# A change to a kernel

A Trainium2 kernel in Tile. Each change is traced through the code before it is run; then its result is given, and at the end why.

## The inputs

From the reference program:

~~~python
D_MODEL = 1024
BATCH = 1
SEQ = 512
DEPTH = 2
HEAD_DIM = 64
A_GROUPS = ((128, 1), (512, 4), (2048, 16))
A_HEADS_PER_GROUP = 4
A_HEADS = A_HEADS_PER_GROUP * len(A_GROUPS)
A_WIDTH = A_HEADS * HEAD_DIM
B_HEADS = D_MODEL // HEAD_DIM
B_WIDTH = B_HEADS * HEAD_DIM
N_A = DEPTH // 2
N_B = DEPTH - N_A
D_FF = 2816
CONV_W = 3
ROPE_DIM = HEAD_DIM // 4
ROPE_THETA = 500000.0
BLK = 128
EPS = 1e-6
NEG = -1e30
kernel_name = "yoco_dilated_fox_convffn_trunk"
_drawn_inputs = setup_inputs
def setup_inputs(seed: int = 0) -> dict:
    key = jax.random.key(seed)
    ks = jax.random.split(key, 14)
    def nrm(k, shape, fan_in):
        return jax.random.normal(k, shape, jnp.float32) * fan_in ** -0.5
    return {
        "x": jax.random.normal(ks[0], (BATCH, SEQ, D_MODEL), jnp.float32),
        "norm_gains": 1.0 + 0.05 * jax.random.normal(ks[1], (DEPTH, 4, D_MODEL), jnp.float32),
        "w_qkv_a": nrm(ks[2], (N_A, D_MODEL, 3 * A_WIDTH), D_MODEL),
        "w_o_a": nrm(ks[3], (N_A, A_WIDTH, D_MODEL), A_WIDTH),
        "w_q_b": nrm(ks[4], (N_B, D_MODEL, B_WIDTH), D_MODEL),
        "w_o_b": nrm(ks[5], (N_B, B_WIDTH, D_MODEL), B_WIDTH),
        "kv_norm": 1.0 + 0.05 * jax.random.normal(ks[6], (D_MODEL,), jnp.float32),
        "w_kvf": nrm(ks[7], (D_MODEL, 2 * B_WIDTH + B_HEADS), D_MODEL),
        "b_f": 3.0 + 0.5 * jax.random.normal(ks[8], (B_HEADS,), jnp.float32),
        "w_up": nrm(ks[9], (DEPTH, D_MODEL, 2 * D_FF), D_MODEL),
        "conv_w": nrm(ks[10], (DEPTH, CONV_W, 2 * D_FF), CONV_W),
        "conv_b": 0.01 * jax.random.normal(ks[11], (DEPTH, 2 * D_FF), jnp.float32),
        "w_down": nrm(ks[12], (DEPTH, D_FF, D_MODEL), D_FF),
    }
def setup_inputs(seed=0):
    import zlib
    import numpy as np
    out = dict(_drawn_inputs(seed))
    spreads = {}
    factors = {'conv_b': 4.734}
    for name, (base, spread) in spreads.items():
        noise = np.random.default_rng([zlib.crc32(name.encode()), seed]).standard_normal(out[name].shape)
        drawn = base * np.exp(spread * noise) if base else spread * noise
        out[name] = __import__('jax').numpy.asarray(drawn.astype(out[name].dtype))
    for name, factor in factors.items():
        out[name] = (out[name] * factor).astype(out[name].dtype)
    return out
~~~

## The kernel

This version passes the check below. Parts that the changes do not touch are left out, as marked.

~~~python
from contextlib import ExitStack
from itertools import chain
import concourse.bass as bass
import concourse.tile as tile
from concourse import mybir
from concourse.masks import make_identity
from concourse._compat import with_exitstack
F32 = mybir.dt.float32
F32R = mybir.dt.float32r
BF16 = mybir.dt.bfloat16
AF = mybir.ActivationFunctionType
ALU = mybir.AluOpType
D = 1024
T = 512
NB = 4
KD = D // 128
HD = 64
DFF = 2816
NF = DFF // 128
# ... lines 20 to 27 stand in the diff
    def __init__(self, nc, new_raw, new_pair, pieces):
        self.nc, self.new_raw, self.new_pair, self.pieces = nc, new_raw, new_pair, pieces
        self.ahead, self.ahead_dma = 4, 2
        self.scales = {}
        self.raw, self.ready, self.half_done = {}, {}, []
        self.n_dma = self.n_split = self.n_get = 0
    def load(self, n):
        while self.n_dma < min(n, len(self.pieces)):
            raw = self.new_raw(self.n_dma)
            for dst, src in self.pieces[self.n_dma](raw):
                self.nc.sync.dma_start(dst, src)
            self.raw[self.n_dma] = raw
            self.n_dma += 1
    def high(self, minus=False):
        if self.n_split < len(self.pieces):
            self.load(self.n_split + 1 + self.ahead_dma)
            raw, pair = self.raw.pop(self.n_split), self.new_pair()
            scales = self.scales.get(self.n_split)
            if scales is None:
                self.nc.scalar.copy(pair[:, 0], raw)
            else:
                for i, g in enumerate(scales):
                    s = slice(i * 1024 // len(scales), (i + 1) * 1024 // len(scales))
                    self.nc.scalar.activation(pair[:, 0, s], raw[:, s], AF.Identity, scale=g)
            self.half_done.append((raw, pair))
            if minus:
                self.minus()
    def minus(self):
        raw, pair = self.half_done[-1]
        self.nc.scalar.activation(pair[:, 1], raw, AF.Copy, scale=-1.0)
    def low(self):
        if self.half_done:
            raw, pair = self.half_done.pop()
            scales = self.scales.get(self.n_split)
            if scales is None:
                self.nc.vector.tensor_tensor(pair[:, 1], raw, pair[:, 0].bitcast(F32), ALU.subtract)
            else:
                for i, g in enumerate(scales):
                    s = slice(i * 1024 // len(scales), (i + 1) * 1024 // len(scales))
                    self.nc.vector.scalar_tensor_tensor(pair[:, 1, s], raw[:, s], g, pair[:, 0, s].bitcast(F32),
                                                        ALU.mult, ALU.subtract)
            self.ready[self.n_split] = (pair[:, 0], pair[:, 1])
            self.n_split += 1
    def take(self, k):
        self.load(self.n_split + k + self.ahead_dma)
        raws = [self.raw.pop(self.n_split + i) for i in range(k)]
        self.n_split += k
        return raws
    def low_added(self):
        if self.half_done:
            raw, pair = self.half_done.pop()
# ... lines 79 to 81 left out
    def high_added(self):
        self.high(True)
        self.low_added()
# ... lines 85 to 88 left out
    def get(self):
        self.n_get += 1
        self.split(self.n_get + self.ahead - 1)
        return self.ready.pop(self.n_get - 1)
@with_exitstack
def trunk_kernel(ctx, tc, x, norm_gains, w_qkv_a, w_o_a, w_q_b, w_o_b, kv_norm, w_kvf, b_f,
                 w_up, conv_w, conv_b, w_down, rope, out):
# ... lines 96 to 99 left out
    p4 = ctx.enter_context(tc.tile_pool(name="p4", bufs=10))
    p2 = ctx.enter_context(tc.tile_pool(name="p2", bufs=8))
    sml = ctx.enter_context(tc.tile_pool(name="sml", bufs=6))
    psp = ctx.enter_context(tc.tile_pool(name="psp", bufs=8, space=bass.MemoryType.PSUM))
    def t8(shape, dt=F32, name="t8"):
        return p8.tile(shape, dt, tag="t8", name=name)
    def t4(shape, dt=F32, name="t4"):
        return p4.tile(shape, dt, tag="t4", name=name)
    def t2(shape, dt=F32, name="t2"):
        return p2.tile(shape, dt, tag="t2", name=name)
    def bank(shape, name="bank"):
        return psp.tile(shape, F32, tag="ps", name=name)
# ... lines 112 to 114 left out
    def cols(w, k0, nk, c0, nc_):
        return w[k0 * 128:(k0 + nk) * 128, c0:c0 + nc_].rearrange("(k p) c -> p k c", p=128)
    wqkv = w_qkv_a[0]
    pieces = []
    def add(f):
        pieces.append(f)
    for g in range(3):
        for s in range(4):
            def f(raw, g=g, s=s):
                v = raw.rearrange("p (k t c) -> p k t c", k=2, t=2)
                src = wqkv.rearrange("(k p) (t c) -> p k t c", p=128, c=256)
                return [(v[:, k], src[:, 2 * s + k, g:g + 4:3, :]) for k in range(2)]
            add(f)
        if g == 0:
            for s in range(2):
                add(lambda raw, s=s: [(raw.rearrange("p (k c) -> p k c", k=4),
                                       cols(wqkv, 4 * s, 4, 1536, 256))])
    for s in range(4):
        add(lambda raw, s=s: [(raw.rearrange("p (k c) -> p k c", k=2), cols(wqkv, 2 * s, 2, 1792, 512))])
    def add_rows(w, chunks):
        for kc in chunks:
# ... lines 136 to 146 stand in the diff
            add(lambda raw, j=j: [(raw, dT[l][j, :, 512:1536])])
        add_rows(w_down[l], range(1, NF, 2))
    add_rows(w_o_a[0], range(6))
    add_ffn(0)
    for hf in range(2):
        for s in range(4):
            add(lambda raw, hf=hf, s=s: [(raw.rearrange("p (k c) -> p k c", k=2),
                                          cols(w_kvf, 2 * s, 2, 1024 + hf * 512, 512))])
            if hf == 1 and s == 0:
                add_cols(w_q_b[0], 0)
        if hf == 0:
            for c in range(8):
                add_cols(w_kvf, c * 128)
    for c in range(1, 8):
        add_cols(w_q_b[0], c * 128)
# ... lines 162 to 164 left out
    def new_raw(n):
        if n >= 6:
            return t4([128, 1024], name="wraw")
        if n % 2 == 0:
            early.append(t8([128, 2, 1024], name="wearly"))
        return early[-1][:, n % 2]
    W = Weights(nc, new_raw, lambda: t8([128, 2, 1024], F32R, name="w"), pieces)
# ... lines 172 to 175 left out
    def load_gain(src, name):
        t = t4([128, D], name=name)
        sp.dma_start(t, bass.AP(tensor=src.tensor, offset=src.offset, ap=[[0, 128], [1, D]]))
        return t
# ... lines 180 to 182 left out
    sp.dma_start(g_row, norm_gains[0, 0].rearrange("(k p) -> k p", p=128))
    zero = t2([128, 512], BF16, name="zero")
    dve.memset(zero, 0.0)
    warm = bank([128, 512], name="warm")
# ... lines 187 to 221 left out
    same = cst.tile([128, 4], F32, name="same")
    def mm3(o, ah, al, bh, bl, first, last, shared=False):
# ... lines 224 to 226 left out
    def rstd_h(b, between=None):
# ... lines 228 to 231 left out
        act.activation(sd, ss, AF.Sqrt, bias=eps_t)
# ... lines 233 to 245 left out
    class Mix:
        def __init__(self, gain):
            self.gain, self.st = gain, {}
# ... lines 249 to 263 left out
        def add(self, b, parts=(slice(0, D),), done=None):
            _, m, sd, _ = self.st.pop(b)
            r = small(1, "rs")
            dve.reciprocal(r, sd)
            for s in parts:
                dve.scalar_tensor_tensor(h[:, b, s], m[:, s], r, h[:, b, s], ALU.mult, ALU.add)
                if done is not None:
                    done(s)
# ... lines 272 to 275 left out
    def transpose_in(b, xn, xT, between=None):
# ... lines 277 to 296 left out
    ALL, LO, HI = slice(0, 512), slice(0, 256), slice(256, 512)
    class Proj:
        def __init__(self, KC, R, get_act):
            self.KC, self.R, self.get_act = KC, R, get_act
            self.w, self.banks, self.done = {}, {}, set()
# ... lines 302 to 317 left out
        def finish(self, bd, ahead, hook=None):
# ... lines 319 to 339 left out
    class Boundary:
        order = (0, 1, 2, 3)
        narrow = False
        def __init__(self, gain_mix, gain_next, name):
            self.mix, self.gain_next, self.name = Mix(gain_mix), gain_next, name
            self.xn, self.r = {}, {}
            self.xT = None
# ... lines 347 to 363 left out
    class SharedBoundary(Boundary):
        order = (2, 3, 0, 1)
        def __init__(self, gain_mix, gains, name):
            super().__init__(gain_mix, None, name)
            self.gains = gains
# ... lines 369 to 410 left out
    class Final:
        order = (2, 3, 0, 1)
        narrow = True
        def __init__(self, gain_mix):
            self.mix = Mix(gain_mix)
        def out(self, b):
            self.mix.add(b, H2, lambda s: sp.dma_start(outv[b * 128:(b + 1) * 128, s], h[:, b, s]))
        def half(self, i, n, hf, o):
            self.mix.half(self.order[i], n, hf, o)
            if n:
                self.out(self.order[i])
        def part(self, b, n, o, c0):
            self.mix.part(b, n, o, slice(c0, c0 + o.shape[-1]), n == 2)
            if n == 2:
                self.out(b)
    def first_products(bd, n):
        bd.norm(3)
        outs = [bank([128, T], name="first") for _ in range(n)]
        ws = []
        for i, o in enumerate(outs):
            ws.append(W.get())
            feat_mm(ws[i], bd.xT, o, LO)
            if i == 0:
                bd.transpose(2)
            if i == 2:
                bd.transpose(3)
        for w, o in zip(ws, outs):
            feat_mm(w, bd.xT, o, HI)
        return outs
    def load_conv(l):
        rows = t2([44, 4, 128], name="cv_rows")
# ... lines 442 to 445 left out
    def conv_columns(rows):
        pc = bank([128, 4, 44], name="cv_ps")
        for j in range(4):
            pe.transpose(pc[:, j, :], rows[:, j, :], ident[:44, :44])
        cp = sml.tile([128, 4, 44], F32, tag="conv", name="conv", bufs=1)
        dve.tensor_copy(cp, pc)
        return cp
    def down_sums(pairs, place, queue, lag, behind):
        live, n = [], len(pairs)
        for i in range(n + lag + behind):
            if i < n:
                l, j = pairs[i]
                a, b = place()
                live.append((a, b))
# ... lines 460 to 463 left out
            if 0 <= i - lag < n:
                a, b = live[i - lag]
                dve.tensor_tensor(a[:, 0:512], a[:, 512:1024], a[:, 0:512], ALU.subtract)
                dve.tensor_tensor(a[:, 512:1024], b[:, 0:512], a[:, 512:1024], ALU.subtract)
                dve.tensor_tensor(b[:, 0:512], b[:, 0:512], a[:, 0:512], ALU.subtract)
                dve.tensor_tensor(b[:, 512:1024], b[:, 512:1024], b[:, 0:512], ALU.subtract)
            i -= lag + behind
            if i >= 0:
                l, j = pairs[i]
                for q, t in enumerate(live[i]):
                    queue.dma_start(dT[l][j, :, q * 1024:q * 1024 + 1024], t)
            yield
    def in_one():
        t = t8([128, 2, 1024], name="dsums")
        return t[:, 0], t[:, 1]
    def in_two():
        return [t4([128, 1024], name="dsums") for _ in range(2)]
    def ffn(l, bd, cp, nxt, ahead):
# ... lines 482 to 513 stand in the diff
            v = [t8([128, 4, T], name=f"xsum{i}") for i in range(2)]
            for i in range(2):
                pool.tensor_tensor(v[i], xT[0][i].bitcast(F32), xT[1][i].bitcast(F32), ALU.add)
            yield
            dve.tensor_tensor(v[0][:, :, LO], v[0][:, :, HI], v[0][:, :, LO], ALU.subtract)
            dve.tensor_tensor(v[0][:, :, HI], v[1][:, :, HI], v[0][:, :, HI], ALU.subtract)
            yield
            dve.tensor_tensor(v[1][:, :, HI], v[1][:, :, HI], v[0][:, :, LO], ALU.subtract)
            dve.tensor_tensor(v[1][:, :, LO], v[1][:, :, LO], v[1][:, :, HI], ALU.subtract)
            yield
            for X, src in ((XA, v[0]), (XB, v[1])):
                X += [t8([128, 4, T], F32R, name="xsh"), t8([128, 4, T], F32R, name="xsl")]
                for k in (0, 2):
# ... lines 527 to 593 stand in the diff
        def pair_load(j):
            if j < ND:
                acts[j] = k = t8([128, 1024], name="dact")
                sp.dma_start(k[:, 0:512], hD[2 * j])
                sp.dma_start(k[:, s2_], hD[2 * j + 1, :, 256:512])
        def pair_sums(j):
            pair_load(j + 1)
            k = acts[j]
            dve.tensor_tensor(k[:, s3_], k[:, a11], k[:, s1_], ALU.subtract)
            dve.tensor_tensor(k[:, s1_], k[:, s1_], k[:, s2_], ALU.add)
            dve.tensor_tensor(k[:, s2_], k[:, s1_], k[:, a11], ALU.subtract)
            pool.dma_start(sD[j], k[:, s2_])
        def pair_highs(j):
            raws[j] = [*W.take(2), acts.pop(j)]
            one[j] = [t8([128, 2, 1024], F32R, name="w") for _ in range(3)]
            for w, r in zip(one[j], raws[j]):
                act.copy(w[:, 0], r)
        def pair_lows(j):
            for w, r in zip(one[j], raws.pop(j)):
                dve.tensor_tensor(w[:, 1], r, w[:, 0].bitcast(F32), ALU.subtract)
        def load_two(j):
            if j < ND:
                later2[j] = k, r4 = t4([128, 768], name="dact2"), t2([128, 512], name="dt4")
# ... lines 617 to 619 left out
        def pair_two(j):
            if j >= ND:
                return
            r1, = W.take(1)
            load_two(j + 1)
            k, r4 = later2.pop(j)
            w, ac = t8([128, 2, 1024], F32R, name="w"), t8([128, 2048], F32R, name="w")
            t4l = t2([128, 512], F32R, name="dt4l")
            act.copy(w[:, 0], r1)
            dve.tensor_tensor(k[:, 0:256], k[:, 256:512], k[:, 0:256], ALU.subtract)
            act.copy(ac[:, 1536:2048], r4)
            act.copy(ac[:, 0:768], k)
            dve.tensor_tensor(w[:, 1], r1, w[:, 0].bitcast(F32), ALU.subtract)
            dve.tensor_tensor(t4l, r4, ac[:, 1536:2048].bitcast(F32), ALU.subtract)
            dve.tensor_tensor(ac[:, 768:1536], k, ac[:, 0:768].bitcast(F32), ALU.subtract)
# ... lines 635 to 637 left out
        def product_of(o, a, q, w, c, bp, first=False):
# ... lines 639 to 662 left out
        def p_1(j, bp):
            p_11(j, bp)
            p_12(j, bp)
        def run(steps):
            for _ in steps:
                pass
        def down(nxt, ahead):
# ... lines 670 to 697 left out
            last = range(ND - LAST, ND)
            for j in range(2, ND - 2):
                for bp in range(2):
                    p_21(j, bp)
                if 2 <= j - 2 < ND - LAST - 2:
                    p_1(j - 2, 0)
                    p_1(j - 2, 1)
                    two.pop(j - 2)
                pair_two(j + 3)
            W.n_get += 3 * ND
            for i, b in enumerate(nxt.order):
                if ahead and i < 3:
                    W.split(W.n_split + 1)
                if b >= 2:
                    nxt.half(i, 0, 1, db[b, 1])
                    for j in range(ND - 2, ND):
                        p_21(j, b - 2)
                    nxt.half(i, 1, 0, db[b, 0])
                    for bp in range(2):
                        p_1(last[0] - 2 + i, bp)
                    if ahead and i == 1:
                        W.split(W.n_split + 1)
                    continue
                narrow = nxt.narrow and i == NB - 1
                for j in last:
                    p_11(j, b, slice(0, 256) if narrow else slice(0, 512))
                if narrow:
                    nxt.part(b, 0, db[b, 0][:, 0:256], 0)
                else:
                    nxt.half(i, 0, 0, db[b, 0])
                for j in last:
                    p_12(j, b)
                if not narrow:
                    nxt.half(i, 1, 1, db[b, 1])
                    continue
                nxt.part(b, 1, db[b, 1], 512)
                for j in last:
                    p_11(j, b, slice(256, 512))
                nxt.part(b, 2, db[b, 0][:, 256:512], 256)
        def half_mm(o, w, x, s, start):
            for k in range(4):
                mm3(o, w[:, 0, k, :], w[:, 1, k, :], x[0][:, k, s], x[1][:, k, s], start and k == 0, k == 3, True)
        def up(w, o, kcs):
            wh, wl = (t.rearrange("p (k c) -> p k c", k=8) for t in w)
            for kc in kcs:
                bh, bl = xs(xT, kc, ALL)
                mm3(o, wh[:, kc, :], wl[:, kc, :], bh, bl, kc == 0, kc == KD - 1)
        base = W.n_get
        first = first_products(bd, 4)
# ... lines 747 to 858 stand in the diff
    st0 = sml.tile([128, 4, 8], F32, tag="st0", name="st0", bufs=1)
    st = sml.tile([128, 3, 4, 8], F32, tag="st", name="st", bufs=1)
    xT = new_xT("xa")
    xP = new_xT("xp")
    rt = sml.tile([128, 2, 4], F32, tag="rt", name="rt", bufs=1)
    rd = tc.dram_tile([T], F32, name="rd")
    def rstd0(b):
        ss, sd = small(1, "s1"), small(1, "sd")
        junk = t2([128, D], BF16, name="junk")
        act.activation(junk, h[:, b, :], AF.Square, scale=1.0 / 32, accum_out=ss)
        act.activation(sd, ss, AF.Sqrt, bias=eps_t)
# ... lines 870 to 877 left out
    def reorder(*blocks):
        for i in range(2):
            for b in blocks:
                for part in range(2):
                    src = by_fourth(xT[part][i][:, :, b * 128:b * 128 + 128])
                    dst = xP[part][i].rearrange("p k (r l) -> p k r l", r=4)[:, :, :, b * 32:b * 32 + 32]
                    pool.tensor_copy(dst, src.bitcast(F32))
    def ax(g, b, kc):
        return xs(xP if g else xT, kc, slice(b * 128, b * 128 + 128))
    qks, qkT, PT, V = {}, {}, {}, {}
    def qk_post(g, b, o):
        if b == 0:
            qks[g] = t8([128, 4, 8, HD], name=f"qk{g}")
        qk = qks[g][:, b]
        act.activation(qk.rearrange("p a d -> p (a d)"), o, AF.Identity, scale=factor(g, b))
        tu = t2([128, 2, 8, 16], name="tu")
# ... lines 894 to 897 left out
        pool.tensor_tensor(tu[:, 0], qk[:, :, 0:16], c2, ALU.mult)
        pool.tensor_tensor(tu[:, 1, :, 0:8], qk[:, :, 8:16], s_lo, ALU.mult)
        pool.tensor_tensor(tu[:, 1, :, 8:16], qk[:, :, 0:8], s_hi, ALU.mult)
# ... lines 901 to 910 left out
    def softmax(g, b, hd, s, mask, p):
        keep = st[:, g, b] if g else st0[:, b]
        dve.tensor_tensor_reduce(p, s, mask, -0.125, BIG, ALU.add, ALU.min, keep[:, hd:hd + 1])
        act.activation(p, p, AF.Exp, bias=keep[:, hd:hd + 1], scale=-1.0, accum_out=keep[:, 4 + hd:5 + hd])
# ... lines 915 to 1008 left out
    def v_proj0(between):
        banks = []
# ... lines 1011 to 1029 left out
    W.ahead = 1
# ... lines 1031 to 1103 left out
    W.ahead = 4
# ... lines 1105 to 1109 left out
    def wide_proj(g, name, post, between):
        banks = [bank([128, T], name=name) for _ in range(4)]
# ... lines 1112 to 1143 left out
    W.ahead = 3
# ... lines 1145 to 1165 left out
    grow = t2([16, 128], name="g_rows")
    sp.dma_start(grow[0:8, :], kv_norm.rearrange("(k p) -> k p", p=128))
    sp.dma_start(grow[8:16, :], norm_gains[1, 0].rearrange("(k p) -> k p", p=128))
    gcol = sml.tile([128, 16], F32, tag="gcol", name="gcol", bufs=1)
    cp = []
    def late():
        combine(2, 0)
        combine(2, 1)
        cp.append(conv_columns(rows))
        pg = bank([128, 16], name="g_ps")
        pe.transpose(pg, grow, ident[:16, :16])
        dve.tensor_copy(gcol, pg)
    bd = Boundary(load_gain(norm_gains[0, 1], "gain01"), load_gain(norm_gains[0, 2], "gain02"), "xb")
    Proj(6, 4, lambda kc: (OT[kc // 2][:, 0, kc % 2, :], OT[kc // 2][:, 1, kc % 2, :])).finish(bd, 4, late)
    wf = t2([128, 8, 16], name="wf")
    sp.dma_start(wf, w_kvf[:, 2048:2064].rearrange("(k p) c -> p k c", p=128))
    wfp = sml.tile([128, 8, 48], F32R, tag="wfp", name="wfp", bufs=1)
    dve.memset(wfp[:, :, 16:32].bitcast(F32), 0.0)
    dve.tensor_copy(wfp[:, :, 0:16], wf)
    dve.tensor_tensor(wfp[:, :, 32:48], wf, wfp[:, :, 0:16].bitcast(F32), ALU.subtract)
    bfc = sml.tile([16, 1], F32, tag="bfc", name="bfc", bufs=1)
    sp.dma_start(bfc, b_f.rearrange("(p o) -> p o", o=1))
    bd2 = SharedBoundary(load_gain(norm_gains[0, 3], "gain03"), gcol, "xk")
    ffn(0, bd, cp[0], bd2, 4)
    kst = {}
    def halves(hh):
        own = slice(64 * hh, 64 * hh + 64)
        return own, slice(64 - 64 * hh, 128 - 64 * hh)
    def keys(c):
        o = bank([128, T], name="k_ps")
        feat_mm(W.get(), bd2.xT, o, ALL)
        if c % 2 == 0:
            kst[c // 2] = t8([128, 4, T], F32R, name=f"kst{c // 2}")
        ts = [kst[(2 * c + hh) // 4][:, (2 * c + hh) % 4, :] for hh in range(2)]
        for hh in range(2):
            own, _ = halves(hh)
            act.copy(ts[hh][own], o[own])
        for hh in range(2):
            own, other = halves(hh)
            dve.tensor_tensor(ts[hh][other], o[own], ts[hh][own].bitcast(F32), ALU.subtract)
    c8 = t2([16, T], name="c8")
    def gates():
        fo = bank([48, T], name="f_ps")
        for kc in range(KD):
            for part in range(2):
                pe.matmul(fo, wfp[:, kc, :], xs(bd2.xT, kc, ALL)[part], start=kc + part == 0,
                          stop=kc + part == KD)
        z = t2([16, T], name="z")
        act.activation(z, fo[0:16], AF.Identity, bias=bfc)
        dve.tensor_tensor(z, fo[32:48], z, ALU.add)
        yield
        u = t2([16, T], name="u")
        e = t2([16, T], name="e")
        dve.tensor_scalar(u, z, -1.0, None, ALU.mult)
        dve.tensor_tensor(u, u, z, ALU.min)
        act.activation(e, u, AF.Exp)
        yield
        dve.tensor_scalar(u, e, 1.0, None, ALU.add)
        dve.scalar_tensor_tensor(e, u, -1.0, e, ALU.add, ALU.subtract)
        dve.tensor_scalar(z, z, 0.0, None, ALU.min)
        lg = t2([16, T], name="lg")
        act.activation(lg, u, AF.Ln)
        dve.reciprocal(u, u)
        yield
        dve.tensor_tensor(e, e, u, ALU.mult)
        dve.tensor_tensor(lg, lg, e, ALU.subtract)
        dve.tensor_tensor(z, z, lg, ALU.subtract)
        dve.memset(u, 1.0)
        yield
        dve.tensor_tensor_scan(c8, u, z, 0.0, ALU.mult, ALU.add)
        dve.tensor_scalar(c8, c8, 8.0, None, ALU.mult)
# ... lines 1237 to 1251 left out
    first, second = bd2.order[:2], bd2.order[2:]
    gate = gates()
    banks = {b: bank([128, 512], name="v_ps") for b in bd2.order}
    wv = []
    W.ahead = 1
# ... lines 1257 to 1290 left out
    def q_high(j):
# ... lines 1292 to 1295 left out
        for hh in range(2):
            own, _ = halves(hh)
# ... lines 1298 to 1328 left out
    banks = [bank([128, 512], name="v_ps") for _ in range(4)]
# ... lines 1330 to 1347 left out
    def f_bias(j, i):
        n = (i + 1) * 128
        bias = t4([128, 2, T], name="bias")
# ... lines 1351 to 1370 left out
    def f_exp(j, i, s):
        n = (i + 1) * 128
        bias = bia.pop((j, i))
# ... lines 1374 to 1389 left out
    def f_transpose(j, i):
        p, _ = prob.pop((j, i))
# ... lines 1392 to 1427 left out
    W.ahead, W.ahead_dma = 1, 1
# ... lines 1429 to 1436 left out
    for n in range(N + 3):
        live = n < N
# ... lines 1439 to 1445 left out
        if live:
# ... lines 1447 to 1454 left out
            if i == 2 and j < 2 or (j, i) >= (6, 2):
                W.low()
# ... lines 1457 to 1459 left out
            if (j, i) in ((7, 1), (7, 2)):
                next(down1)
# ... lines 1462 to 1471 left out
                    f_out_high(ju)
        if live and i == 0:
            q_high(j + 1)
        if live and (i == (j < 2) if j < 6 else (j, i) >= (6, 1) and W.n_split < wo + 4):
            W.high()
    for _ in range(2):
        next(down1)
    f_out_low(7)
    W.ahead, W.ahead_dma = 4, 2
    cp = conv_columns(load_conv(1))
    bd = Boundary(load_gain(norm_gains[1, 1], "gain11"), load_gain(norm_gains[1, 2], "gain12"), "xc")
    po.finish(bd, 4)
    ffn(1, bd, cp, Final(load_gain(norm_gains[1, 3], "gain13")), 0)
_INS = ["x", "norm_gains", "w_qkv_a", "w_o_a", "w_q_b", "w_o_b", "kv_norm", "w_kvf", "b_f",
        "w_up", "conv_w", "conv_b", "w_down"]
_OUTS = [((1, 512, 1024), "float32")]
def _rope_table():
    import numpy as np
    inv = np.float32(500000.0) ** (-np.arange(0, 16, 2, dtype=np.float32) / np.float32(16))
    ang = np.arange(T, dtype=np.float32)[:, None] * inv.astype(np.float32)[None, :]
    c, s = np.cos(ang), np.sin(ang)
    t = np.concatenate([c, c, -s, s], axis=1).astype(np.float32)
    n = np.arange(T)
    g1 = n.reshape(128, 4).T.reshape(-1)
    return np.ascontiguousarray(t[np.concatenate([n, g1])].reshape(8, 128, 32).transpose(1, 0, 2))
def kernel(**inputs):
# ... lines 1498 to 1505 left out
    for name, a in vals:
        arrays[f"in_{name}_dram"] = a
        args.append(nc.dram_tensor(f"in_{name}_dram", a.shape, _mybir.dt.from_np(a.dtype), kind="ExternalInput").ap())
    for i, (shape, dtype) in enumerate(_OUTS):
        dt = _mybir.dt.from_np(_np.dtype(dtype))
        args.append(nc.dram_tensor(f"out_{i}_dram", shape, dt, kind="ExternalOutput").ap())
# ... lines 1512 to 1515 left out
~~~

## The check

Each version is built for the chip and then run in the instruction-level simulator with its race detector on. The run must end, and the outputs must be finite and agree with the reference within bounds. A version can fail by a data race, a semaphore race, a deadlock, NaN or inf, wrong values, a read of memory that it has not written, or a refusal by the build. The simulator fills memory that was never written with NaN and refuses most reads of bytes that still belong to an earlier tile. Tile gives a tile its slot at its first write; tiles of one tag take their slots in the order in which the code first writes them, while other ready work may be reordered; a deadlock over slots is found when the kernel is built.

## Change 1, to the kernel above

~~~diff
--- before.py
+++ after.py
@@ -20,8 +20,7 @@
 EPS = 1e-6
 NEG = -1e30
 BIG = 3.0e38
-SEVEN = 4, 5, 7, 8, 10, 11, 13, 14, 16, 17, 19
-ADDED = (6, 9, 12, 15, 18), (18, 20)
+PAIRS = tuple(range(4, 20, 2))
 ND = NF // 2
 LAST = 3
 class Weights:
@@ -136,11 +135,17 @@
             add(lambda raw, kc=kc: [(raw, w[kc * 128:(kc + 1) * 128, :])])
     def add_cols(w, c):
         add(lambda raw, c=c: [(raw.rearrange("p (k c) -> p k c", k=8), cols(w, 0, 8, c, 128))])
+    def add_block(w, q, c):
+        add(lambda raw, q=q, c=c: [(raw.rearrange("p (k c) -> p k c", k=4), cols(w, 4 * q, 4, c, 256))])
     dT = [tc.dram_tile([ND, 128, 2048], F32, name=f"dT{l}") for l in range(2)]
     def add_ffn(l):
         for c in range(NF):
-            add_cols(w_up[l], c * 128)
-            add_cols(w_up[l], DFF + c * 128)
+            if c in PAIRS:
+                for q, f in ((0, 0), (0, DFF), (1, DFF), (1, 0)):
+                    add_block(w_up[l], q, f + c * 128)
+            elif c - 1 not in PAIRS:
+                add_cols(w_up[l], c * 128)
+                add_cols(w_up[l], DFF + c * 128)
         for j in range(ND):
             add(lambda raw, j=j: [(raw[:, 0:512], w_down[l][j * 256:j * 256 + 128, 0:512]),
                                   (raw[:, 512:1024], dT[l][j, :, 0:512])])
@@ -482,32 +487,31 @@
         hD = tc.dram_tile([NF, 128, T], F32, name="hD")
         sD = tc.dram_tile([ND, 128, 256], F32, name="sD")
         hc = {}
-        def taps(c, banks, between=None):
-            bb = t4([128, 2, T], name="bb")
-            for s, ch in ((0, c), (1, NF + c)):
-                ps = banks[s]
-                act.activation(bb[:, s, :], ps, AF.Identity, bias=cp[:, 3, ch:ch + 1], scale=cp[:, 2, ch:ch + 1])
-                dve.scalar_tensor_tensor(bb[:, s, 1:], ps[:, :T - 1], cp[:, 1, ch:ch + 1], bb[:, s, 1:],
-                                         ALU.mult, ALU.add)
-                dve.scalar_tensor_tensor(bb[:, s, 2:], ps[:, :T - 2], cp[:, 0, ch:ch + 1], bb[:, s, 2:],
-                                         ALU.mult, ALU.add)
-                if s == 0 and between is not None:
-                    between()
-            return bb
-        gated = []
-        def product():
-            if gated:
-                c, bb = gated.pop()
+        def tap(bb, c, s, ps):
+            ch = c + s * NF
+            act.activation(bb[:, s, :], ps, AF.Identity, bias=cp[:, 3, ch:ch + 1], scale=cp[:, 2, ch:ch + 1])
+            dve.scalar_tensor_tensor(bb[:, s, 1:], ps[:, :T - 1], cp[:, 1, ch:ch + 1], bb[:, s, 1:], ALU.mult, ALU.add)
+            dve.scalar_tensor_tensor(bb[:, s, 2:], ps[:, :T - 2], cp[:, 0, ch:ch + 1], bb[:, s, 2:], ALU.mult, ALU.add)
+        class Chunk:
+            def __init__(self, c, banks):
+                self.c, self.banks = c, banks
+            def tap(self, s):
+                if s == 0:
+                    self.bb = t4([128, 2, T], name="bb")
+                tap(self.bb, self.c, s, self.banks[s])
+            def taps(self):
+                self.tap(0)
+                self.tap(1)
+                self.gelu()
+            def gelu(self):
+                act.activation(self.bb[:, 0, :], self.bb[:, 0, :], AF.Gelu_apprx_tanh)
+            def product(self):
+                c = self.c
                 if c - 1 in hc:
                     pool.dma_start(hD[c - 1], hc.pop(c - 1))
                 hc[c] = t2([128, T], name="hc")
-                dve.tensor_tensor(hc[c], bb[:, 0, :], bb[:, 1, :], ALU.mult)
-        def glu(c, bb):
-            act.activation(bb[:, 0, :], bb[:, 0, :], AF.Gelu_apprx_tanh)
-            gated.append((c, bb))
-        def post(c, banks, between=None):
-            product()
-            glu(c, taps(c, banks, between))
+                dve.tensor_tensor(hc[c], self.bb[:, 0, :], self.bb[:, 1, :], ALU.mult)
+                del self.bb
         xT = None
         XA, XB = [], []
         def sums_in():
@@ -527,67 +531,83 @@
                     act.copy(X[0][:, k:k + 2], src[:, k:k + 2])
                     dve.tensor_tensor(X[1][:, k:k + 2], src[:, k:k + 2], X[0][:, k:k + 2].bitcast(F32), ALU.subtract)
                     yield
-        halves, rest, late = {}, {}, []
-        def split_pair(pair, src, n=1024):
-            act.copy(pair[:, 0, :n], src)
-            yield
-            dve.tensor_tensor(pair[:, 1, :n], src, pair[:, 0, :n].bitcast(F32), ALU.subtract)
-        def add_low(w, raw):
-            act.activation(w[:, 1], raw, AF.Copy, scale=-1.0)
-            pool.dma_start(w[:, 1], raw, accum_op=ALU.add)
-        def sub_low(w, raw, n=1024):
-            dve.tensor_tensor(w[:, 1, :n], raw, w[:, 0, :n].bitcast(F32), ALU.subtract)
-        def weights_a(c):
-            if c >= NF:
-                return
-            if c not in SEVEN:
-                for i in range(2):
-                    if c in ADDED[i]:
-                        W.high_added()
-                    else:
-                        W.high()
-                        W.low()
-                    yield
-                return
-            r0, r1 = W.take(2)
-            w = [t8([128, 2, 1024], F32R, name="w") for _ in range(2)]
-            sa, sb = (t4([128, 1024], name="wsum") for _ in range(2))
-            a11, a12, a21, a22 = r0[:, 0:512], r0[:, 512:1024], r1[:, 0:512], r1[:, 512:1024]
-            act.copy(w[0][:, 0], r0)
-            if c - 1 not in SEVEN:
-                add_low(w[0], r0)
-            dve.tensor_tensor(sa[:, 0:512], a11, a21, ALU.subtract)
-            dve.tensor_tensor(sb[:, 0:512], a21, a22, ALU.add)
-            yield
-            dve.tensor_tensor(sa[:, 512:1024], sb[:, 0:512], a11, ALU.subtract)
-            if c - 1 not in SEVEN:
-                act.copy(w[1][:, 0], sa)
-                add_low(w[1], sa)
-            v = [t.rearrange("p s (q k c) -> p s q k c", q=2, k=4) for t in w]
-            halves[c] = dict(A11=v[0][:, :, 0], A12=v[0][:, :, 1], S3=v[1][:, :, 0], S2=v[1][:, :, 1])
-            rest[c] = w, r0, a12, a22, sa, sb
-        def weights_b(c):
-            if c not in rest:
-                return
-            (w0, w1), r0, a12, a22, sa, sb = rest.pop(c)
-            if c - 1 in SEVEN:
-                act.copy(w1[:, 0], sa)
-                sub_low(w0, r0)
-            w = [t8([128, 2, 1024], F32R, name="w") for _ in range(2)]
-            dve.tensor_tensor(sb[:, 512:1024], a12, sa[:, 512:1024], ALU.subtract)
-            act.copy(w[1][:, 0, 0:512], a22)
-            if c - 1 in SEVEN:
-                sub_low(w1, sa)
-            yield
-            act.copy(w[0][:, 0], sb)
-            if c - 1 in SEVEN:
-                late.append(lambda: sub_low(w[0], sb))
-            else:
-                add_low(w[0], sb)
-            sub_low(w[1], a22, 512)
-            v = [t.rearrange("p s (q k c) -> p s q k c", q=2, k=4) for t in w]
-            halves[c].update(S1=v[0][:, :, 0], S4=v[0][:, :, 1], A22=v[1][:, :, 0])
-            yield
+        def X(i):
+            return xT[0][i], xT[1][i]
+        class Pair:
+            def __init__(self, c):
+                self.c, self.t, self.f = c, {}, {}
+            def take(self, *keys):
+                self.f.update(zip(keys, W.take(len(keys))))
+            def add(self, key, a, b, op, out=None):
+                f = self.f
+                f[key] = out if out is not None else t4([128, 1024], name="wsum")
+                dve.tensor_tensor(f[key], f[a], f[b], op)
+            def s1(self):
+                self.add("S1", "A21", "A22", ALU.add)
+            def s3(self):
+                self.add("S3", "A11", "A21", ALU.subtract, self.f["A21"])
+            def s2(self):
+                self.add("S2", "S1", "A11", ALU.subtract)
+            def s4(self):
+                self.add("S4", "A12", "S2", ALU.subtract)
+            def high(self, key, added=False):
+                self.t[key] = w = t8([128, 2, 1024], F32R, name="w")
+                act.copy(w[:, 0], self.f[key])
+                if added:
+                    pool.tensor_scalar(w[:, 1], w[:, 0].bitcast(F32), -1.0, 1.0, ALU.mult, ALU.mult)
+                    pool.dma_start(w[:, 1], self.f[key], accum_op=ALU.add)
+            def low(self, key):
+                w = self.t[key]
+                dve.tensor_tensor(w[:, 1], self.f[key], w[:, 0].bitcast(F32), ALU.subtract)
+            def prod(self, key, outs, x, s, start=False):
+                w = self.t.pop(key).rearrange("p s (k c) -> p s k c", k=4)
+                for i, o in enumerate(outs):
+                    half_mm(o, w[:, :, :, i * 128:i * 128 + 128], x, s, start)
+            def new_banks(self):
+                return [bank([128, T], name="up") for _ in range(2)]
+            def at(self, banks, s):
+                return [o[:, s] for o in banks]
+            def keep(self, banks, s):
+                t = t2([128, 2, 256], name="csum")
+                for i, o in enumerate(banks):
+                    act.copy(t[:, i], o[:, s])
+                return t
+            def p_1(self):
+                self.G = self.new_banks()
+                self.prod("A11", self.at(self.G, HI), X(0), LO, True)
+            def keep_1(self):
+                self.k1 = self.keep(self.G, HI)
+            def p_7(self):
+                self.V = self.new_banks()
+                self.prod("S3", self.at(self.V, LO), XA, HI, True)
+            def keep_7(self):
+                self.k7 = self.keep(self.V, LO)
+            def p_6(self):
+                self.prod("S2", self.at(self.G, HI), XB, HI)
+            def keep_2(self):
+                self.k2 = self.keep(self.G, HI)
+            def p_4(self):
+                self.prod("A22", self.at(self.V, LO), XB, LO)
+            def p_5(self):
+                self.prod("S1", self.at(self.G, HI), XA, LO)
+            def p_2(self):
+                self.prod("A12", self.at(self.G, LO), X(1), LO)
+            def p_3(self):
+                self.prod("S4", self.at(self.G, HI), X(1), HI)
+            def sum_3(self):
+                for i, v in enumerate(self.V):
+                    dve.tensor_tensor(v[:, LO], v[:, LO], self.k2[:, i], ALU.add)
+                del self.k2
+            def sum_4(self):
+                for i, (g, v) in enumerate(zip(self.G, self.V)):
+                    dve.tensor_tensor(v[:, HI], g[:, HI], self.k7[:, i], ALU.add)
+                del self.k7
+            def sum_1(self):
+                for i, g in enumerate(self.G):
+                    dve.tensor_tensor(g[:, LO], g[:, LO], self.k1[:, i], ALU.add)
+                del self.k1
+            def chunks(self):
+                return [Chunk(self.c + i, (self.G[i], self.V[i])) for i in range(2)]
         acts, one, two, raws, later2 = {}, {}, {}, {}, {}
         H = slice(0, 512), slice(512, 1024)
         a11, s1_, s3_, s2_ = (slice(i * 256, i * 256 + 256) for i in range(4))
@@ -747,112 +767,154 @@
         xT = bd.xT
         extra = sums_in()
         next(extra)
-        post(0, first[0:2])
+        done, last = Chunk(0, first[0:2]), Chunk(1, first[2:4])
+        done.taps()
         next(extra)
-        post(1, first[2:4])
-        W.ahead = 1
+        done.product()
+        last.taps()
+        W.ahead, W.ahead_dma = 1, 3
         W.split(base + 7)
         W.high_added()
-        steps = iter(())
-        begun = None
-        before = None
-        for c in range(2, NF):
-            if c == NF - 4:
+        pairs = [Pair(c) for c in PAIRS]
+        p, n = pairs[0:2]
+        banks = p.new_banks()
+        up(W.get(), banks[0], range(KD))
+        for _ in range(3):
+            next(extra, None)
+        p.take("A11", "A21", "A22")
+        p.high("A11", True)
+        p.s1()
+        p.s3()
+        up(W.get(), banks[1], range(KD))
+        run(extra)
+        p.high("S1", True)
+        done, last = last, Chunk(2, banks)
+        banks = p.new_banks()
+        up(W.get(), banks[0], range(KD))
+        done.product()
+        last.tap(0)
+        p.high("S3")
+        p.s2()
+        last.tap(1)
+        p.high("S2")
+        last.gelu()
+        p.take("A12")
+        p.low("S3")
+        p.s4()
+        up(W.get(), banks[1], range(KD))
+        p.high("A22", True)
+        p.low("S2")
+        last.product()
+        n.take("A11")
+        n.high("A11", True)
+        p.p_1()
+        p.keep_1()
+        prev, m = None, [Chunk(3, banks)]
+        for i, p in enumerate(pairs):
+            W.n_get += 4
+            n, n2 = (pairs[i + k] if i + k < len(pairs) else None for k in (1, 2))
+            a, b = m[0], m[-1]
+            p.p_7()
+            if prev:
+                prev.sum_1()
+            a.tap(0)
+            p.high("A12", True)
+            p.keep_7()
+            p.p_6()
+            a.tap(1)
+            if n:
+                n.take("A21", "A22")
+                n.s1()
+            else:
+                W.high_added()
+            p.high("S4")
+            p.keep_2()
+            p.p_4()
+            a.gelu()
+            if prev:
+                b.tap(0)
+            a.product()
+            p.low("S4")
+            p.p_5()
+            p.sum_3()
+            if n:
+                n.s3()
+            if prev:
+                b.tap(1)
+            if n:
+                n.high("A22", True)
+                n.p_1()
+            else:
+                W.high_added()
+                begun = W.get(), bank([128, T], name="up")
+                up(*begun, range(4))
+            p.sum_4()
+            if n:
+                n.high("S3")
+            if prev:
+                b.gelu()
+            if n:
+                n.high("S1", True)
+            p.p_2()
+            if n:
+                n.s2()
+            if prev:
+                b.product()
+            if n:
+                n.take("A12")
+                n.s4()
+                n.keep_1()
+            else:
+                W.high_added()
                 pair_load(0)
-            steps = chain(steps, weights_b(c + 1), weights_a(c + 2))
-            if c + 2 == SEVEN[0]:
-                steps = chain(steps, weights_b(c + 2))
-            if c in SEVEN:
-                w = halves.pop(c)
-                W.n_get += 2
-                x11, x21, x22 = [(xT[0][i], xT[1][i], s) for i, s in ((0, LO), (1, LO), (1, HI))]
-                if begun:
-                    banks, s1, s17 = begun
-                else:
-                    banks = [bank([128, T], name="up") for _ in range(2)]
-                    s1, s17 = (t2([128, 256], name="csum") for _ in range(2))
-                s12 = t2([128, 256], name="csum")
-                o1, o2, o3, o4 = banks[0][:, LO], banks[0][:, HI], banks[1][:, LO], banks[1][:, HI]
-                def prod(o, a, x, start=False, w=w):
-                    half_mm(o, w[a], x[0:2], x[2], start)
-                def begin():
-                    act.copy(s1, o1)
-                    prod(o3, "S3", (*XA, HI), True)
-                    dve.tensor_tensor(s17, o3, s1, ALU.add)
-                    prod(o2, "S2", (*XB, HI))
-                def join():
-                    dve.tensor_tensor(s12, o2, s1, ALU.add)
-                if begun:
-                    prod(o2, "S2", (*XB, HI))
-                    product()
-                    join()
-                    bb = taps(*before)
-                else:
-                    prod(o1, "A11", x11, True)
-                    product()
-                    bb = taps(*before, begin)
-                    join()
-                prod(o3, "A22", (*XB, LO))
-                prod(o1, "A12", x21)
-                prod(o2, "S1", (*XA, LO))
-                next(steps, None)
-                glu(before[0], bb)
-                next(steps, None)
-                if c + 1 in SEVEN:
-                    next(steps, None)
-                dve.tensor_tensor(o4, o2, s17, ALU.add)
-                if c + 1 in SEVEN:
-                    begun = ([bank([128, T], name="up") for _ in range(2)],
-                             *(t2([128, 256], name="csum") for _ in range(2)))
-                    b1, b3 = (o[:, LO] for o in begun[0])
-                    prod(b1, "A11", x11, True, halves[c + 1])
-                    act.copy(begun[1], b1)
-                    prod(b3, "S3", (*XA, HI), True, halves[c + 1])
-                else:
-                    begun = W.get(), bank([128, T], name="up")
-                    up(*begun, range(4))
-                prod(o2, "S4", x22)
-                if c + 1 not in SEVEN:
-                    next(steps, None)
-                dve.tensor_tensor(o3, o3, s12, ALU.add)
-                if c + 1 in SEVEN:
-                    late.pop()()
-                    dve.tensor_tensor(begun[2], b3, begun[1], ALU.add)
-                else:
-                    next(steps, None)
-                dve.tensor_tensor(o2, o2, s1, ALU.add)
-            else:
-                banks = [bank([128, T], name="up") for _ in range(1 if begun else 2)]
-                if begun:
-                    w, first = begun
-                    banks = [first, *banks]
-                for s in range(2):
-                    if s == 0 and begun:
-                        up(*begun, range(4, KD))
-                        begun = None
-                    else:
-                        up(W.get(), banks[s], range(KD))
-                    if s == 0 and before:
-                        product()
-                        bb = taps(*before, (lambda: pair_lows(0)) if c == NF - 1 else None)
-                        next(steps, None)
-                        glu(before[0], bb)
-                        if c >= NF - 2:
-                            pair_highs(c - NF + 2)
-                            pair_sums(c - NF + 3)
-                    next(steps, None)
-                    for _ in range(3):
-                        next(extra, None)
-            if c + 1 not in SEVEN or c + 2 in SEVEN:
-                run(steps)
-            before = c, banks
-            if c == NF - 3:
-                pair_sums(0)
-        post(*before, lambda: pair_lows(1))
+            p.p_3()
+            if n:
+                n.high("S2")
+            if n2:
+                n2.take("A11")
+                n2.high("A11", True)
+            if n:
+                n.low("S3")
+                n.low("S2")
+            prev, m = p, p.chunks()
+        W.ahead_dma = 2
+        W.high_added()
+        pair_sums(0)
+        a, b = m
+        banks = [begun[1], bank([128, T], name="up")]
+        up(*begun, range(4, KD))
+        prev.sum_1()
+        a.tap(0)
+        a.tap(1)
+        a.gelu()
+        b.tap(0)
+        a.product()
+        up(W.get(), banks[1], range(KD))
+        b.tap(1)
+        b.gelu()
+        pair_highs(0)
+        pair_sums(1)
+        last = Chunk(NF - 2, banks)
+        banks = prev.new_banks()
+        up(W.get(), banks[0], range(KD))
+        b.product()
+        last.tap(0)
+        pair_lows(0)
+        last.tap(1)
+        last.gelu()
+        pair_highs(1)
+        pair_sums(2)
+        up(W.get(), banks[1], range(KD))
+        last.product()
+        last = Chunk(NF - 1, banks)
+        last.tap(0)
+        pair_lows(1)
+        last.tap(1)
+        last.gelu()
         pair_highs(2)
         pair_sums(3)
         pair_lows(2)
-        product()
+        last.product()
         pool.dma_start(hD[NF - 1], hc.pop(NF - 1))
         down(nxt, ahead)
         W.ahead = 4
~~~

### Trace

1. The hunks, in order.
 - Constants: `SEVEN`/`ADDED` become `PAIRS = 4, 6, ..., 18`.
 - `add_block` and `add_ffn`: w_up pieces for a pair become four [128, 4, 256] blocks.
 - `taps`/`product`/`glu`/`post` become `tap` and `Chunk` (tags t4 `bb`, t2 `hc`; DRAM `hD`).
 - `weights_a`/`weights_b` become `Pair` (t4 `wsum`, t8 `w`, t2 `csum`, PSUM `up`), with a Pool `tensor_scalar` before the accumulating DMA.
 - The chunk loop becomes a prologue, eight pair trips and an epilogue.

2. Do pieces and counters agree? Chunks 0..3 give 8 pieces, the eight pairs 32, and chunks 20 and 21 give 4: 44, as before, so later indices such as `wo` do not shift. Block order is (0,0), (0,DFF), (1,DFF), (1,0). Takes name them `"A11","A21","A22"`, then `"A12"`, then the next pair's `"A11"`. With A's row as gate/up and its column as the K half, these are the right blocks. `first_products` leaves n_get at base+4. `W.split(base + 7)` and `high_added` make pieces 4..7 ready, and chunks 2 and 3 get exactly those. Takes carry n_split to base+40, and `W.n_get += 4` eight times carries n_get from base+8 to base+40. Four `high_added` calls then serve pieces 40..43, read by four `W.get()`: `begun`, then three in the epilogue. The pieces after them go to `pair_highs`. Counters close.

3. Is the algebra right? `sums_in` leaves XA LO = B12-B11 (T1), XA HI = B22-B12 (T3), XB HI = B22-T1 (T2), XB LO = B21-T2 (minus T4). Weights: S1 = A21+A22, S3 = A11-A21, S2 = S1-A11, S4 = A12-S2. For S3, `self.f["A21"]` is overwritten in place. In prologue and loop alike `s1` is called before `s3`, so S1 reads the old A21 and Tile orders the write behind it.
 - G HI: P1, +P6, +P5, then +P3 gives C12.
 - G LO: P2 + k1 gives C11.
 - V LO: P7, plus the A22 product with -T4, plus k2 = P1+P6, gives C21.
 - V HI: `g[:, HI]` (P1+P6+P5) + k7 (P7) gives C22.
 `sum_4` is issued before `p_3`, so it reads G HI without P3. G is the gate bank and V the up bank, matching `Chunk(self.c + i, (self.G[i], self.V[i]))` and `ch = c + s * NF`.

4. Do the written-bits agree? `p_1` starts on G HI, which by the Trainium skill's PSUM page clears the bits of the whole bank. `p_6`, `p_5` and `p_3` find HI set and add; `p_2` finds LO clear and overwrites. `p_7` starts on V LO and `p_4` adds. No other start touches these banks while live. V HI is written only by DVE and read only by taps, so its bits do not matter. The body of `mm3` is left out; its call in `half_mm` is unchanged.

5. Is every low part written before its product? A11, S1, A22 and A12 go through `added=True`; S3, S2 and S4 through `low`. `p.low("S4")` comes before `p_3`, `n.low("S3")` and `n.low("S2")` before the next trip's `p_7` and `p_6`. In the added form Pool writes -high into `w[:, 1]`, then a Pool-issued DMA accumulates the raw. The skill's DMA page makes accumulate and cast a GpSimd DMA, which this is. Both operands of the new `tensor_scalar` are in SBUF. Tile orders the DMA behind the Pool write and the matmul behind the DMA.

6. Do eight PSUM banks suffice? At `p.p_7()` in a middle trip: previous pair 4, p.G 2, p.V 2 = 8. `n.p_1()` follows all four taps of the previous pair (`b.tap(1)` is before it), so 4 are free and 2 are taken: 6. In trip 0 the held banks are chunk 3's 2 plus 4. In the last trip `begun` adds 1 to 4; the epilogue reaches 6, and its last pair of banks comes after `b.tap(1)`. DVE/ACT tile inputs per instruction: one PSUM operand, one SBUF operand or scalars.

7. Do ten t4 slots deadlock? Prologue at `p.s2()`: gain, A11, S3, A22, three raws ahead, S1, bb2, S2 = 10. Fits. After `take("A12")` one raw more, with A11 and S1 gone: 9; S4 follows `low("S3")`. Trip 1: gain, n.A11, n.A21, n.A22, three ahead, S4, bb of a, S1 = 10, and then `b.tap(0)` asks for an eleventh before `a.product()`. Is that a cycle? `a.product()` needs only its own taps, its gelu and an `hc` slot; `p.low("S4")` needs only S4 and its high. Neither depends on b's tile. Both are later in the code on DVE, but ready work may be reordered ahead of the blocked tap, and either frees a slot. This is the tightest place.

8. t2 in steady state: p.k1, n.k1, k7, k2 and two `hc` at most, below 8; each `csum` is 2*256*4 = 2048 bytes. t8 weights in a trip: at most S1, S3, S2, A22, A11 and about one more, plus four XA/XB tiles. The old scheme held four 8 KiB tiles for the current chunk and up to four for the next, plus the same four. The depth of p8 is left out, but demand does not grow there.

9. `hc` order: chunks 0, 1, 2, 3, then a and b of each pair, then 20 and 21. Each product flushes its predecessor, and the last line flushes `NF - 1`. `pair_load(0)` to `pair_load(4)` read hD rows 0..9, long flushed. `prev.sum_1()` precedes `a.tap(0)` both in the loop and after it.

10. Names: inside `Chunk.tap`, `tap(...)` resolves to the enclosing function, since class scope is not seen by methods. `X` in `sums_in` is local to it. Removed `split_pair`, `add_low` and `sub_low` have no printed remaining caller; parts of `down` are left out.

11. Weighing: no fault was found. More chunks (16 against 11) use the seven-product form, with the same kind of rounding, so a small loss of margin is plausible. The riskiest new access is the bb of `b.tap(0)` as an eleventh t4 tile, closed by the independence of `a.product()` from it. The forecast is that this version should pass.

Verdict before the run: it passes the check (chance of passing: 77 in 100).

### Result

The version deadlocked.

~~~text
DeadlockException: Deadlock detected!
Tile bb_2795 (needed by I-2796, InstActivation from kernel.py::492) is waiting for a slot of tag 't4' of pool 'p4' (bufs=10); all of that tag's slots are held by bb_2721, gain03_1976, wraw_2521, wraw_2523, wraw_2652, wraw_2685, wraw_2759, wraw_2761, wsum_2654, wsum_2763.
If the tiles on a line above must be live at the same time, raise bufs= for their tag or give some of them another tag.
  line 1574, in kernel: with _tile.TileContext(nc) as tc:
~~~

## Trying a fix

`bb_2795` is the tile that `b.tap(0)` writes in the second trip; it finds all ten `t4` slots held. `bb_2721` is chunk a's, `gain03_1976` the gain, `wsum_2654` S4 of `p`, `wsum_2763` S1 of `n`. The six `wraw` tiles are A11, A21, A22 and A12 of `n` plus two raws ahead, 2759 and 2761. Step 7 counted an eleventh tile but let `a.product()` and `p.low("S4")` overtake it. Both follow `b.tap(0)` and its two DVE instructions in the code; the stop shows that neither got ahead, likely because DVE keeps that order. A repair can put the last reads of `bb_2721` and `wsum_2654` before the new tile. Moving `b.tap(0)` costs no slot and keeps the load distance.

~~~diff
--- before.py
+++ after.py
@@ -832,8 +832,8 @@
             p.p_4()
             a.gelu()
+            a.product()
+            p.low("S4")
             if prev:
                 b.tap(0)
-            a.product()
-            p.low("S4")
             p.p_5()
             p.sum_3()
~~~

In code order `a.product()` and `p.low("S4")` now leave eight `t4` tiles, and b's `bb` makes nine. The later `n.s2()` also reaches nine, and the peak of the next trip is ten at `n.s1()`, which fits. `b.tap(1)` still precedes `n.p_1()`, so the PSUM count stays. The pool p8, whose depth is left out, and the epilogue were hidden by the stop; their demand looks no higher than before, so a pass is likely. Chance of passing: 80 in 100.

The patched version passed the check.

The run confirms that the deadlock is gone; the patched version was not run on a chip. The patch cures the fault. It gives up the early start of b's first tap, beside `a.product()` and the low part of S4. Going below `a.product()` alone would count ten, which fits too, but no run tested it. The epilogue has the old order, `b.tap(0)` before `a.product()`, and passed with fewer `t4` tiles live.

## Why change 1 failed

The rule, where the engines keep the order of the code, is that a tag's live tiles, counted in code order, should not exceed its `bufs` at a first write whose slot only later lines free. That order is one that the code itself gives; an overtaking that Tile may make is not assured, and why none came here is not printed.

Before the change, `product()` stood ahead of the next `taps`, so one `bb` was live at a time, with `W.ahead_dma` at two.

On a chip. The build stops while the instructions are being ordered, so no program exists and nothing reaches a chip.

The trace in hindsight. Step 7 went wrong at its last move. It counted ten tiles correctly, with `b.tap(0)` asking for the eleventh, and then closed the suspicion because `a.product()` and `p.low("S4")` do not depend on b's tile. That independence shows only that the data permit such an order. The trace assumed without checking that the scheduler would choose it; "may be reordered" permits that and does not promise it.

The printed order was enough to lower the chance of passing: both releases follow the request in the code, and the old loop put `product()` ahead of the next `taps`. Step 11 repeated the same closure while naming this access the riskiest. The patched version passed with these lines only reordered. Steps 2 and 6, on the pieces and the banks, hold.

To carry over. When a Tile change reorders a software pipeline, count each tag's live tiles in code order at every first write, including long-lived ones such as a gain. Where the engines keep the order of the code, treat a count above `bufs` whose releasing lines come later as a likely deadlock, even when those lines are independent of the waiting tile.
